# A change to a kernel

A Trainium2 kernel in raw Bass. Each change is traced through the code before it is run; then its result is given, and at the end why.

## The inputs

From the reference program:

~~~python
D_MODEL = 1024
BATCH = 1
SEQ = 512
DEPTH = 2
GRID_W = 64
CTX_LEN = 256
EPS = 1e-6
FOURIER_HEADS = 4
FOURIER_HEAD_DIM = D_MODEL // 8
FOURIER_WIDTH = FOURIER_HEADS * FOURIER_HEAD_DIM
HEAD_DIM = 64
N_Q_HEADS = (D_MODEL // 2) // HEAD_DIM
N_KV_HEADS = 2
GQA_GROUP = N_Q_HEADS // N_KV_HEADS
ATTN_WIDTH = N_Q_HEADS * HEAD_DIM
KV_WIDTH = N_KV_HEADS * HEAD_DIM
Q_END = FOURIER_WIDTH + ATTN_WIDTH
IN_WIDTH = Q_END + 2 * KV_WIDTH
MIX_WIDTH = FOURIER_WIDTH + ATTN_WIDTH
WINDOW = 128
BLOCK = 128
ROPE_THETA = 10000.0
POOL_WINDOWS = (2, 4, 8, 16)
POOL_GROUP = D_MODEL // len(POOL_WINDOWS)
FFN_HIDDEN = ((-(-8 * D_MODEL // 3)) + 255) // 256 * 256
N_EVEN = (DEPTH + 1) // 2
N_ODD = DEPTH // 2
DEPTH_2 = 1
MEM_LEN = 256
NSA_HEADS = 8
NSA_KV_HEADS = 2
NSA_GROUP = NSA_HEADS // NSA_KV_HEADS
SB_HEADS = 8
MIX_WIDTH_2 = (NSA_HEADS + SB_HEADS) * HEAD_DIM
CMP_LEN = 32
CMP_STRIDE = 16
CMP_HIDDEN = 256
SEL_BLOCK = 64
SEL_TOPK = 16
WINDOW_2 = 512
Q_BLOCK = 128
def setup_inputs(seed=0):
    out = dict(first_inputs(seed))
    for name, value in second_inputs(seed + 1).items():
        if name != "x":
            out[name + "_2"] = value
    return out
def setup_inputs(seed=0):
    import zlib
    import numpy as np
    out = dict(_drawn_inputs(seed))
    spreads = {}
    factors = {'ctx': 3.263,
     'norm_mix_g': 3.261,
     'attn_sink': 64.0,
     'nsa_q_norm_2': 8.0,
     'nsa_kc_norm_2': 8.0,
     'nsa_ks_norm_2': 8.0,
     'nsa_kw_norm_2': 8.0,
     'cmp_pos_k_2': 8.0,
     'cmp_pos_v_2': 3.285,
     'mem_x_norm_2': 8.0,
     'mem_kv_norm_2': 8.0,
     'mem_q_norm_2': 8.0,
     'mem_k_norm_2': 8.0,
     'ffn2_norm_2': 3.237}
    for name, (base, spread) in spreads.items():
        noise = np.random.default_rng([zlib.crc32(name.encode()), seed]).standard_normal(out[name].shape)
        drawn = base * np.exp(spread * noise) if base else spread * noise
        out[name] = __import__('jax').numpy.asarray(drawn.astype(out[name].dtype))
    for name, factor in factors.items():
        out[name] = (out[name] * factor).astype(out[name].dtype)
    return out
~~~

## The kernel

This version passes the check below. Parts that the changes do not touch are left out, as marked.

~~~python
from contextlib import ExitStack
import numpy as np
import concourse.bass as bass
from concourse import mybir
ALU = mybir.AluOpType
ACT = mybir.ActivationFunctionType
AXX = mybir.AxisListType.X
F32 = mybir.dt.float32
F32R = mybir.dt.float32r
BF16 = mybir.dt.bfloat16
I32 = mybir.dt.int32
P = 128
T = 512
# ... lines 14 to 19 left out
SLOT = 2048
NEG = -1e30
EPS = 1e-6
# ... lines 23 to 31 left out
CST = {"ident": 0, "ones": 128, "bd": 256, "eps": 384, "one": 385, "freq": 386, "valid": 387, "zero": 388, "half": 389, "pick": 390, "sign1": 394, "sign2": 396}
NCST = 398
# ... lines 34 to 50 left out
    def up(self, *keys):
        return self._raise(1, keys)
# ... lines 53 to 58 left out
        self.kind, self.src, self.tag = kind, src, tag
# ... lines 60 to 65 left out
        src = A["ada_w"][layer, k * 256:(k + 1) * 256, j * 1024:(j + 1) * 1024]
# ... lines 67 to 120 left out
def program(nc, A, out, tables):
    ctx = ExitStack()
    with ctx:
        def signal(name):
            return Signal(ctx.enter_context(nc.semaphore(name)), tables.setdefault(name, {}))
        MM, ST, SC, PT, AO = (signal(n) for n in ("pe_product", "pe_statistic", "pe_scores", "pe_turned", "pe_attended"))
        WHI, AX, AE, EX, AF = (signal(n) for n in ("act_weight_hi", "act_split", "act_copied", "act_exp", "act_function"))
        WLO, VX, VE, VS, VA, VF = (signal(n) for n in ("dve_weight_lo", "dve_split", "dve_copied", "dve_softmax",
                                                       "dve_modulation", "dve_result"))
# ... lines 130 to 136 left out
        def sb(name, shape, dt=F32, stack=ctx):
            return stack.enter_context(nc.sbuf_tensor(name, shape, dt))
# ... lines 139 to 141 left out
        pb = [ps[:, i * 512:(i + 1) * 512] for i in range(8)]
# ... lines 143 to 147 left out
        raw = [sbr(f"raw{i}", [P, SLOT]) for i in range(2)]
        acc = sbr("acc", [P, 1024])
        vec = sbr("vec", [P, NVEC])
        cst = sbr("cst", [P, NCST])
# ... lines 152 to 158 left out
        tmp = [sbr(f"tmp{i}", [P, 512]) for i in range(4)]
        ssum = sbr("ssum", [P, 512])
        sm = sbr("sm", [P, 2, 16])
        hs = sbr("hs", [P, 6, 8])
# ... lines 163 to 168 left out
        part = ExitStack()
# ... lines 170 to 176 left out
        part = ExitStack()
# ... lines 178 to 210 left out
        q2 = sb("q2", [P, 4, T], F32, second)
        ksT = sb("ksT", [P, 2, T], F32, second)
        kwT = sb("kwT", [P, 2, T], F32, second)
# ... lines 214 to 216 left out
        rcol = sb("rcol", [P, 4], F32, second)
# ... lines 218 to 220 left out
        kcC = sb("kcC", [P, 2 * NCMP], F32, second)
        vcC = sb("vcC", [32, 256], F32, second)
        hid = sb("hid", [P, 2, 2 * NCMP], F32, second)
        part = ExitStack()
        kcr = sb("kcr", [P, 2, T], F32, part)
        kb = sb("kb", [P, 16, 2 * NCMP], F32, part)
        kbh = sb("kbh", [P, 16, 2 * NCMP], F32R, part)
        kbl = sb("kbl", [P, 16, 2 * NCMP], F32R, part)
# ... lines 229 to 234 stand in the diff
        pr2 = sb("pr2", [P, 2, 4, T], F32, part)
        pt2 = sb("pt2", [P, 2, 4 * T], F32, part)
        part.close()
        second.close()
        part = ExitStack()
        qm = sb("qm", [P, 2, T], F32, part)
        pr3 = sb("pr3", [P, 2, 4, LC], F32, part)
        pt3 = sb("pt3", [P, 2, 2 * T], F32, part)
# ... lines 243 to 248 left out
        gq8, eh = cf[:, 0:1], hs[:, 5, 0:4]
# ... lines 250 to 252 left out
        ident = cst[:, 0:128]
        def v_(name, c=0, w=1):
            return vec[:, VEC[name][0] + c:VEC[name][0] + c + w]
        def k_(name):
            return cst[:, CST[name]:CST[name] + 1]
# ... lines 258 to 268 left out
        before = {c: chunks[i - 1] for i, c in enumerate(chunks) if i}
# ... lines 270 to 277 left out
        def act_weights(e, u):
            while at["act"] < len(worder) and worder[at["act"]] <= u:
# ... lines 280 to 284 left out
                e.copy(wh[k % 2][:, 0:n], raw[i % 2][:, 0:n]).then_inc(*WHI.up(i))
# ... lines 286 to 291 left out
        def pool_unit(e, i):
            layer, j, k = units[i].tag
            e.wait_ge(*RAW[i % 2][i])
            for kk in range(2):
                w = raw[i % 2][:, kk * 1024:(kk + 1) * 1024]
# ... lines 297 to 300 left out
                else:
                    e.tensor_scalar(w, w, col, None, ALU.mult).then_inc(*GA.up(("row", i, kk)))
                    e.wait_ge(*GA["row", i, kk])
                    e.tensor_tensor(acc[:, :], acc[:, :], w, ALU.add).then_inc(
                        *GA.up((i, kk), *([i, ("sum", layer, j, k)] if kk else [])))
        def dve_units(e, u):
            while at["dve"] <= u:
# ... lines 308 to 316 left out
                elif units[i].kind == "ada":
                    layer, j, k = units[i].tag
                    e.wait_ge(*RAW[i % 2][i])
                    for kk in range(2):
# ... lines 321 to 327 left out
                        else:
                            e.wait_ge(*(VA[i, 0] if kk else rows_summed(max(p for p in range(i) if units[p].kind == "ada"), 1)))
                            e.scalar_tensor_tensor(out=acc[:, :], in0=w, scalar=col, in1=acc[:, :], op0=ALU.mult,
                                                   op1=ALU.add).then_inc(*VA.up((i, kk), *([i, ("sum", layer, j, k)] if kk else [])))
# ... lines 332 to 367 left out
        def pe_modulation(e, layer, j, bank=7):
# ... lines 369 to 374 left out
        def dve_modulation(e, layer, j, bank=7):
            e.wait_ge(*MM["ada", layer, j])
            e.transpose(pb[bank][:, 256:512], pb[bank][:, 0:256]).then_inc(*VA.up(("turned", layer, j)))
            e.wait_ge(*VA["turned", layer, j])
            e.tensor_tensor(ada[layer][:, j * 8:j * 8 + 8], pb[bank][:, 256:512:32], v_("ab1" if layer else "ab0", j * 8, 8),
                            ALU.add).then_inc(*VA.up(("m", layer, j)))
# ... lines 381 to 395 left out
        def pe_proj(e, bank, u, col, src_h, src_l, stage=None, nk=NC, k0=0, start=True, stop=True, n=T, kw=0):
# ... lines 397 to 422 left out
        def pe_sums(e, key, src, heads, n, at=0):
# ... lines 424 to 427 left out
            m.then_inc(*ST.up(("sums", key)))
        def act_root(e, key, i, heads, n, mean, at=0):
            nb = (n + P - 1) // P
            w = P if nb > 1 else n
            e.wait_ge(*ST["sums", key])
            e.activation(hs[0:w, i, 0:nb * heads], pb[7][0:w, at:at + nb * heads], ACT.Sqrt,
                         bias=cst[0:w, CST["eps"]:CST["eps"] + 1], scale=1.0 / mean).then_inc(*AF.up(("root", key)))
        def dve_token_term(e, stage):
            e.wait_ge(*(AF["root", stage] if stage == 3 else ST["sums", stage]))
            e.tensor_scalar(eh, pb[7][:, 0:4], EPS / D, EPS * EPS, ALU.mult, ALU.add).then_inc(*VF.up(("token term", stage)))
        def dve_head_mean(e, key, i, stage):
            e.wait_ge(*ST["sums", key])
            e.wait_ge(*VF["token term", stage])
            e.scalar_tensor_tensor(out=hs[:, i, :].rearrange("p (b h) -> p b h", h=2),
                                   in0=pb[7][:, 8 * i:8 * i + 8].rearrange("p (b h) -> p b h", h=2), scalar=1.0 / 64,
                                   in1=eh.unsqueeze(2).broadcast_to([P, 4, 2]), op0=ALU.mult, op1=ALU.add).then_inc(
                                       *VF.up(("mean", key)))
        def act_head_root(e, key, i):
            e.wait_ge(*VF["mean", key])
            e.activation(hs[:, i, :], hs[:, i, :], ACT.Sqrt).then_inc(*AF.up(("root", key)))
        def act_head_in(e, key, bank, dst, sq):
            e.wait_ge(*MM["in2", key])
            e.activation(tmp[sq][:, :], pb[bank], ACT.Square).then_inc(*AF.up(("square", key)))
            e.copy(dst, pb[bank]).then_inc(*AE.up(("raw", key)))
        def dve_inverse(e, key, i, heads, n):
            nb = (n + P - 1) // P
            w = P if nb > 1 else n
            h = hs[0:w, i, 0:nb * heads]
            e.wait_ge(*AF["root", key])
            e.reciprocal(h, h).then_inc(*VF.up(("inverse", key)))
        def pe_spread(e, key, i, heads, n, bank, o=0):
# ... lines 459 to 465 left out
            m.then_inc(*ST.up(("spread", key)))
        def act_squares(e, key, src, n, ready, tmp_free, ssum_free):
            e.wait_ge(*ready)
            for c in range(NC):
                if c == 0:
                    if ssum_free:
                        e.wait_ge(*ssum_free)
                    e.activation(ssum[:, 0:n], src[:, c, 0:n], ACT.Square).then_inc(*AF.up(("square", key, c)))
                else:
                    if c > 2:
                        e.wait_ge(*VF["square", key, c - 2])
                    elif tmp_free:
                        e.wait_ge(*tmp_free)
                    e.activation(tmp[2 + c % 2][:, 0:n], src[:, c, 0:n], ACT.Square).then_inc(*AF.up(("square", key, c)))
        def dve_squares(e, key, n):
            for c in range(1, NC):
                e.wait_ge(*AF["square", key, c])
                if c > 1:
                    e.wait_ge(*VF["square", key, c - 1])
                e.tensor_tensor(ssum[:, 0:n], ssum[:, 0:n], tmp[2 + c % 2][:, 0:n], ALU.add).then_inc(*VF.up(("square", key, c)))
# ... lines 486 to 493 left out
        def dve_norm(e, key, src, n, factor, shift, dh, dl, bank):
# ... lines 495 to 499 left out
            e.wait_ge(*ST["spread", key])
# ... lines 501 to 516 left out
        def dve_head_scaled(e, key, src, gain, n, bank=6):
            e.wait_ge(*ST["spread", key])
            e.scalar_tensor_tensor(out=src, in0=src, scalar=gain, in1=pb[bank][:, 0:n], op0=ALU.mult,
                                   op1=ALU.mult).then_inc(*VF.up(("normed", key)))
        def pe_head_spread(e, key, i, n, bank=6):
            e.wait_ge(*VF["inverse", key])
            pe_spread(e, key, i, 2, n, bank)
        def pe_rope(e, key, rot, src, n=T, bank=5):
            e.matmul(pb[bank][:, 0:n], rot, src, start=True, stop=True).then_inc(*ST.up(("rot", key)))
        def dve_rope(e, key, i, src, cos, sin, scale, n=T, bank=5):
            e.wait_ge(*ST["rot", key])
            e.scalar_tensor_tensor(out=tmp[i][:, 0:n], in0=pb[bank][:, 0:n], scalar=scale, in1=sin, op0=ALU.mult,
                                   op1=ALU.mult).then_inc(*VF.up(("rotated", key)))
            e.scalar_tensor_tensor(out=src, in0=src, scalar=scale, in1=cos, op0=ALU.mult, op1=ALU.mult).then_inc(
                *VF.up(("rope a", key)))
            e.wait_ge(*VF["rope a", key])
            e.tensor_tensor(src, src, tmp[i][:, 0:n], ALU.add).then_inc(*VF.up(("rope", key)))
        def dve_rope_landed(e, key, i, src, other, landed, cos, sin, scale, name):
# ... lines 535 to 538 left out
            e.scalar_tensor_tensor(out=src, in0=src, scalar=scale, in1=cos, op0=ALU.mult, op1=ALU.mult).then_inc(
                *VF.up(("rope a", key)))
            e.wait_ge(*VF["rope a", key])
            e.tensor_tensor(src, src, tmp[i][:, :], ALU.add).then_inc(*VF.up(("rope", key)))
# ... lines 543 to 577 left out
        def dve_max(e, J):
            for g in range(J.heads):
# ... lines 580 to 583 left out
                else:
                    e.tensor_reduce(m, ps[:, o:o + J.width], AXX, ALU.max).then_inc(*VS.up((J.name, "raw max", J.n, g)))
                    e.wait_ge(*VS[J.name, "raw max", J.n, g])
# ... lines 587 to 599 left out
        def dve_scale(e, J):
            nh = J.heads
            rs, es = sm[:, J.par, 4:4 + nh], sm[:, J.par, 8:8 + nh]
            if J.sink is not None:
                e.wait_ge(*EX[J.name, "sink", J.n, nh - 1])
                e.tensor_tensor(rs, rs, es, ALU.add).then_inc(*VS.up((J.name, "sum", J.n)))
# ... lines 606 to 608 left out
            e.reciprocal(rs, rs).then_inc(*VS.up((J.name, "inverse", J.n)))
            e.wait_ge(*VS[J.name, "inverse", J.n])
# ... lines 611 to 621 left out
        def pe_turn(e, J, banks=(4, 5, 7)):
            e.wait_ge(*VS[J.name, "diagonal", J.n])
            for k, group in score_groups(J):
                if k >= len(banks):
                    e.wait_ge(*turned(J, k - len(banks)))
                bank = pb[banks[k % len(banks)]]
# ... lines 628 to 669 left out
        def dve_residual(e, stage, c, bank, coef):
            e.wait_ge(*MM[stage, "out", c])
            e.scalar_tensor_tensor(out=xT[:, c, :], in0=pb[bank], scalar=coef, in1=xT[:, c, :], op0=ALU.mult,
                                   op1=ALU.add).then_inc(*VF.up((stage, "residual", c)))
        def act_square(e, stage, c):
# ... lines 675 to 677 left out
            if c > 2:
                e.wait_ge(*VF["square", stage, c - 2])
            dst = ssum if c == 0 else tmp[2 + c % 2]
            e.activation(dst[:, :], xT[:, c, :], ACT.Square).then_inc(*AF.up(("square", stage, c)))
        def dve_square(e, stage, c):
            if c:
                e.wait_ge(*AF["square", stage, c])
                if c > 1:
                    e.wait_ge(*VF["square", stage, c - 1])
                e.tensor_tensor(ssum[:, :], ssum[:, :], tmp[2 + c % 2][:, :], ALU.add).then_inc(*VF.up(("square", stage, c)))
        def act_split_x(e, key, c, gain, dh=xh):
            e.activation(dh[:, c, :], xT[:, c, :], ACT.Identity, scale=gain).then_inc(*AX.up((key, c)))
        def dve_split_x(e, key, c, gain, dh=xh, dl=xl):
# ... lines 691 to 904 left out
            e.tensor_tensor(x[:, :, 0:256], x[:, :, 0:256], x[:, :, 256:512], ALU.add).then_inc(*VF.up(("sums", n)))
# ... lines 906 to 1118 left out
        def pe_mix_out(e, name, stage):
            for n in range(4):
                u = of[name, n]
                e.wait_ge(*WLO[u])
                for cc in range(2):
# ... lines 1124 to 1127 left out
                    pe_proj(e, c % 2, u, cc * P, xh, xl, stage if c == 0 else None, NC - k0, k0, k0 == 0, kw=k0).then_inc(
# ... lines 1129 to 1147 left out
        GATE_BANK, GATE_COPY = (5, 4), (tmp[3], ssum)
# ... lines 1149 to 1165 left out
        def act_gate_copy(e, f, i):
            e.wait_ge(*(ST["sums", NORMED[f][0]] if i else VF["square", "out", 7] if f == 1 else GP["square", "pool", 5]))
# ... lines 1168 to 1178 left out
        def pe_first_gates(e, f):
# ... lines 1180 to 1188 left out
            if f == 1:
                e.wait_ge(*VF["square", stage, 7])
                pe_sums(e, stage, ssum, 1, T)
            pe_proj(e, GATE_BANK[0], u, 0, *gained[f], ("pre", f)).then_inc(*MM.up((f, 0)))
            if f == 2:
                e.wait_ge(*AF["square", "pool", 7])
                e.wait_ge(*GP["square", "pool", 5])
# ... lines 1196 to 1200 left out
            m.then_inc(*ST.up(("turned", "shift", f)))
            e.wait_ge(*VF["inverse", stage])
            pe_spread(e, stage, 1, 1, T, 6)
            pe_proj(e, GATE_BANK[1], u, P, *gained[f]).then_inc(*MM.up((f, 1), ("w", u)))
        def pe_pool_sums(e):
# ... lines 1206 to 1208 left out
            m.then_inc(*ST.up(("sums", "pool")))
# ... lines 1210 to 1214 left out
        def dve_shifted(e, f):
            e.wait_ge(*ST["turned", "shift", f])
# ... lines 1217 to 1219 left out
        def pe_ffn(e, f, stage):
            for g in range(NF // 2):
# ... lines 1222 to 1225 left out
                elif g == 0:
# ... lines 1227 to 1230 left out
                    if f == 4:
                        e.wait_ge(*VF["square", "memory", 7])
# ... lines 1233 to 1241 left out
                for cc in range(2):
# ... lines 1243 to 1250 left out
                    if i == 0 and f == 4:
                        e.wait_ge(*VF["inverse", "memory"])
# ... lines 1253 to 1319 left out
        def dve_gate(e, f, i):
# ... lines 1321 to 1326 left out
            src, roots = (GATE_COPY[i][:, :], pb[6]) if f < 3 else (pb[i % 2], rsx)
            e.tensor_tensor(tmp[i % 2][:, :], src, roots, ALU.mult).then_inc(*VF.up(("gate", f, i)))
        def dve_ffn(e, f, coef, each):
            for g in range(NF // 2):
# ... lines 1331 to 1344 left out
                if g == 0 and f == 4:
                    e.wait_ge(*ST["spread", "memory"])
                    e.tensor_copy(rsx, pb[6]).then_inc(*VF.up("roots"))
                    e.wait_ge(*VF["roots"])
# ... lines 1349 to 1359 left out
                    e.tensor_tensor(t, pb[2 + cc], t, ALU.mult).then_inc(*VF.up(("up", f, i)))
# ... lines 1361 to 1434 left out
        def pe_pool(e):
# ... lines 1436 to 1441 left out
            e.wait_ge(*VF["square", 1, 7])
# ... lines 1443 to 1453 left out
        def act_pool_square(e, c):
# ... lines 1455 to 1457 left out
            if 2 < c < 6:
                e.wait_ge(*GP["square", "pool", c - 2])
            dst = ssum if c == 0 else tmp[2 + c % 2] if c < 6 else tmp[c - 6]
            e.activation(dst[:, :], xT[:, c, :], ACT.Square).then_inc(*AF.up(("square", "pool", c)))
# ... lines 1462 to 1472 left out
        def dve_pool(e):
# ... lines 1474 to 1481 left out
            e.tensor_tensor(cf[:, 40:48], ada[1][:, 16:24], v_("pscale", 0, 8), ALU.mult).then_inc(*VF.up("pool gains"))
            dve_inverse(e, 1, 0, 1, T)
            e.wait_ge(*AE["pool", "shift", 1])
            e.wait_ge(*VF["inverse", 1])
# ... lines 1486 to 1501 left out
        def pool_squares(e, stage, parts, n=NC - 1):
            for c in range(1, n):
                e.wait_ge(*AF["square", stage, c])
                if c > 1:
                    e.wait_ge(*GP["square", stage, c - 1])
                e.tensor_tensor(ssum[:, :], ssum[:, :], parts[c % 2], ALU.add).then_inc(*GP.up(("square", stage, c)))
        def act_both(e, c):
# ... lines 1509 to 1512 left out
            e.activation(dst, xT[:, c, :], ACT.Square, scale=v_("fin", c)).then_inc(*AF.up(("ss2", c)))
            act_split_x(e, "n3", c, cf[:, c:c + 1])
        def dve_both(e, c):
            if c:
# ... lines 1517 to 1519 left out
                e.tensor_tensor(ss2, ss2, tmp[c % 2][:, :], ALU.add).then_inc(*VF.up(("ss2", c)))
            dve_split_x(e, "n3", c, cf[:, c:c + 1])
        def pe_both_sums(e):
            e.wait_ge(*VF["square", 2, 7])
# ... lines 1524 to 1526 left out
            m.then_inc(*ST.up("both sums"))
        def act_both_root(e):
            h, h2 = hs[:, 2, 0:4], hs[:, 2, 4:8]
            e.wait_ge(*ST["both sums"])
            e.activation(h, pb[7][:, 0:4], ACT.Sqrt, bias=k_("eps"), scale=1.0 / D).then_inc(*AF.up("root first"))
            e.wait_ge(*VF["second mean"])
            e.activation(h2, h2, ACT.Sqrt, bias=k_("eps")).then_inc(*AF.up("root second"))
        def dve_both_inverse(e):
            h, h2 = hs[:, 2, 0:4], hs[:, 2, 4:8]
            e.wait_ge(*AF["root first"])
            e.reciprocal(h, h).then_inc(*VF.up("inverse first"))
            e.wait_ge(*VF["inverse first"])
            e.scalar_tensor_tensor(out=h2, in0=pb[7][:, 4:8], scalar=1.0 / D, in1=h, op0=ALU.mult, op1=ALU.mult).then_inc(
                *VF.up("second half mean"))
            e.wait_ge(*VF["second half mean"])
            e.tensor_tensor(h2, h2, h, ALU.mult).then_inc(*VF.up("second mean"))
            e.wait_ge(*AF["root second"])
            e.reciprocal(h2, h2).then_inc(*VF.up("inverse second"))
            e.wait_ge(*VF["inverse second"])
            e.tensor_tensor(h2, h2, h, ALU.mult).then_inc(*VF.up("inverse both"))
        def pe_both_spread(e):
            e.wait_ge(*VF["inverse both"])
            pe_spread(e, "second", 2, 1, T, 6, o=4)
            pe_spread(e, "first", 2, 1, T, 5)
        def dve_both_spread(e):
            e.wait_ge(*ST["spread", "second"])
            e.tensor_copy(rsx, pb[6]).then_inc(*VF.up("both roots"))
            e.wait_ge(*ST["spread", "first"])
            for c in range(NC):
                e.scalar_tensor_tensor(out=xT[:, c, :], in0=xT[:, c, :], scalar=v_("fin", c), in1=pb[5], op0=ALU.mult,
                                       op1=ALU.mult).then_inc(*VF.up(("final", c)))
            e.wait_ge(*VF["both roots"])
        def pe_head_sums(e, key, sq, at, free, n=T):
# ... lines 1560 to 1565 stand in the diff
        def pe_cmp(e, z, k):
            u = of["cmp", z, k]
            hi, lo = halves(u)
            e.wait_ge(*WLO[u])
            if k == 0:
                e.wait_ge(*VX["blocks", z])
            for kk in range(8):
                m = mm3(e, pb[3][0:2 * NCMP, 0:256], kbh[:, 8 * k + kk, :], kbl[:, 8 * k + kk, :], hi[:, kk, :], lo[:, kk, :],
                        k == 0 and kk == 0, k == 1 and kk == 7)
            m.then_inc(*MM.up(("w", u), *([("cmp", z)] if k else [])))
        def pe_cmp_turn(e, z):
            e.wait_ge(*AF["gelu", z])
            for f in range(2):
                m = e.transpose(pb[3][:, f * 64:f * 64 + 2 * NCMP], hidt[0:2 * NCMP, f * P:(f + 1) * P],
                                cst[0:2 * NCMP, 0:2 * NCMP])
            m.then_inc(*ST.up(("turned", "hid", z)))
        def pe_w_in(e):
            u = of["q2", 0]
            e.wait_ge(*WLO[u])
            e.wait_ge(*VF[3, "residual", 5])
            pe_proj2(e, (0, 1), u, xh, xl, "n4", [("in2", "q0"), ("in2", "q1")])
            e.wait_ge(*VF["square", 3, 7])
            pe_sums(e, 3, ssum, 1, T)
# ... lines 1589 to 1600 stand in the diff
                for b in range(4):
                    m = e.matmul(pb[bank][:, b * P:(b + 1) * P], sel[rows33, b * P:(b + 1) * P], src, start=True, stop=True)
                m.then_inc(*ST.up(("angles", z)))
            u = of["q2", 2]
# ... lines 1605 to 1644 stand in the diff
                m = mm3(e, pb[0][0:24, :], hi[:, k, P:P + 24], lo[:, k, P:P + 24], xh[:, k, :], xl[:, k, :], k == 0, k == NC - 1)
            m.then_inc(*MM.up(("in2", "gates"), ("w", u)))
            e.wait_ge(*AE["raw", "kw"])
            e.wait_ge(*AE["hid", 0])
            e.wait_ge(*LAND["w2c"]["w2c"])
            for f in range(2):
                m = e.matmul(pb[1][:, 0:2 * NCMP], w2c[:, 0, f, :], hid[:, f, :], start=f == 0, stop=f == 1)
            m.then_inc(*MM.up(("in2", "kc")))
            e.wait_ge(*VE["scaled", "vw"])
            e.wait_ge(*AE["values", "vs"])
            pe_values(e, "vw", tmp[0], T, 4)
            pe_cmp(e, 1, 0)
            n = 2 * NCMP
            for s, name in enumerate(("sq", "sk")):
                for y in range(2):
                    u = of[name, y]
                    sides = name == "sq" and y == 1
                    if not sides:
                        e.wait_ge(*WLO[u])
                    for cc in range(2):
# ... lines 1665 to 1667 left out
                        if name == "sq" and c == 0:
                            e.wait_ge(*VE["scaled", "gates"])
                        elif name == "sq" and c == 1:
# ... lines 1671 to 1673 left out
                        else:
                            e.wait_ge(*VE["sq", 2 + c])
                        pe_proj(e, cc, u, cc * P, xh, xl).then_inc(*MM.up(("in2", name, c), *([("w", u)] if cc else [])))
                        if name == "sq" and c == 0:
                            pe_head_sums(e, "kc", 0, 0, VF["mean", "kw"], n)
                        elif name == "sq" and c == 1:
                            for b in range(4):
                                m = e.transpose(pb[2][:, b * 24:(b + 1) * 24], tmp[1][0:24, b * P:(b + 1) * P], cst[0:24, 0:24])
                            m.then_inc(*ST.up(("turned", "gates")))
                            e.wait_ge(*VF["normed", "kw"])
                            pe_head_spread(e, "kc", 3, n)
                        elif name == "sq" and c == 2:
# ... lines 1686 to 1688 left out
                    if name == "sq" and y == 0:
                        pe_cmp(e, 1, 1)
                    elif name == "sq":
# ... lines 1692 to 1699 left out
            for tb in range(4):
                e.wait_ge(*(AF["sigmoid"], AE["hid", 1], AE["values", "vw"], AE["sv", (0, 0)])[tb])
# ... lines 1702 to 1713 left out
        def act_late_values(e, tb):
            e.wait_ge(*MM["sv", 1, tb])
            e.activation(vsb[:, tb, 256:512], late_values(tb), ACT.Identity, scale=rcol[:, tb:tb + 1]).then_inc(
# ... lines 1717 to 1725 left out
        def act_hid(e, z):
            e.wait_ge(*ST["turned", "hid", z])
            if z:
                e.wait_ge(*MM["in2", "kc"])
            e.copy(hid[:, :, :], pb[3][:, 0:128].rearrange("p (f n) -> p f n", f=2)[:, :, 0:2 * NCMP]).then_inc(
                *AE.up(("hid", z)))
        def act_w_in(e):
            n = 2 * NCMP
            act_ahead(e, of["q2", 0])
            act_head_in(e, "q0", 0, q2[:, 0, :], 0)
            act_head_in(e, "q1", 1, q2[:, 1, :], 1)
# ... lines 1737 to 1761 stand in the diff
            act_hid(e, 0)
            act_ahead(e, of["cmp", 1, 0])
            e.wait_ge(*MM["in2", "kc"])
            e.copy(kcC[:, :], pb[1][:, 0:n]).then_inc(*AE.up("kc"))
            e.wait_ge(*AE["kc"])
            e.wait_ge(*ST["turned", "vw"])
            e.activation(tmp[0][:, 0:n], kcC[:, :], ACT.Square).then_inc(*AF.up(("square", "kc")))
            act_values(e, "vw", pb[4], T, v2w)
            act_ahead(e, of["sq", 0])
            act_root(e, "kc", 3, 2, n, 64)
            e.wait_ge(*ST["turned", "gates"])
            e.activation(gts[:, :, :], pb[2][:, 0:96].rearrange("p (a b) -> p a b", a=4), ACT.Sigmoid).then_inc(*AF.up("sigmoid"))
            act_weight_sides(e, of["sq", 1])
            act_gelu(e, 1)
            act_ahead(e, of["sq", 1])
# ... lines 1777 to 1782 left out
            for tb in range(4):
                e.wait_ge(*MM["sv", 0, tb])
                e.activation(vsb[:, tb, 0:256], pb[2 + tb % 3][:, 0:256], ACT.Identity,
                             scale=rcol[:, tb:tb + 1]).then_inc(*AE.up(("sv", (0, tb))))
# ... lines 1787 to 1789 left out
        def dve_angles(e):
# ... lines 1791 to 1796 left out
            pi = float(np.float32(3.1415925))
# ... lines 1798 to 1800 left out
            step(e.tensor_scalar(ang, ang, cst[rows33, CST["freq"]:CST["freq"] + 1], None, ALU.mult))
            for parts in turns():
                last()
                step(e.tensor_scalar(ni, ang, float(parts[0]), None, ALU.mult))
                last()
                step(e.tensor_copy(nf, ni))
                for p in parts[1:]:
                    last()
                    step(e.scalar_tensor_tensor(out=ang, in0=nf, scalar=-float(p), in1=ang, op0=ALU.mult, op1=ALU.add))
# ... lines 1810 to 1812 left out
            step(e.tensor_scalar(nf, ang, float(np.pi / 2), None, ALU.add))
            last()
            step(e.tensor_scalar(an[rows33, 3, :], nf, pi, float(-2 * np.pi), ALU.is_gt, ALU.mult))
            last()
            step(e.tensor_tensor(nf, nf, an[rows33, 3, :], ALU.add))
            last()
            e.tensor_scalar(nf, nf, pi, -pi, ALU.min, ALU.max).then_inc(*VF.up("angles"))
        def dve_compressed(e, z, key):
            e.wait_ge(*MM["in2", key])
            e.tensor_tensor(kcr[:, z, :], pb[z], rsm[:, :], ALU.mult).then_inc(*VF.up(("compressed", z)))
        def dve_blocks(e, z):
            e.wait_ge(*VF["compressed", z])
            for j in range(2):
                rows = slice(j * 64, (j + 1) * 64)
                for par in range(2):
                    for half in range(2):
# ... lines 1829 to 1832 left out
                        m = e.tensor_tensor(dst, src[:, par], pe, ALU.add)
# ... lines 1834 to 1839 left out
        def dve_stick_in(e, name, c):
            e.wait_ge(*MM["in2", name, c])
            if name == "sq":
                e.scalar_tensor_tensor(out=qsT[:, c, :], in0=pb[c % 2], scalar=0.125, in1=rsm[:, :], op0=ALU.mult,
                                       op1=ALU.mult).then_inc(*VE.up((name, c)))
            else:
                e.tensor_tensor(ksbT[:, c, :], pb[c % 2], rsm[:, :], ALU.mult).then_inc(*VE.up((name, c)))
        def dve_scaled(e, key, dst, src, factor, free):
            e.wait_ge(*MM["in2", key])
            e.wait_ge(*free)
            e.tensor_tensor(dst, src, factor, ALU.mult).then_inc(*VE.up(("scaled", key)))
        second_rope = {"q0": (q2[:, 0, :], 0, 2), "q1": (q2[:, 1, :], 1, 3), "q2": (q2[:, 2, :], 2, 2), "q3": (q2[:, 3, :], 3, 3),
                       "ks": (ksT[:, 0, :], 0, 2), "kw": (kwT[:, 0, :], 1, 3)}
        def pool_second_pairs(e, key):
            src, slot, _ = second_rope[key]
            e.wait_ge(*VF["normed", key])
# ... lines 1856 to 1858 left out
                for to, by in ((o, o + 8), (o + 8, o)):
                    e.dma_start(pairs2[to:to + 8, slot, :], src[by:by + 8]).then_inc(
                        *PAIRS[slot].landed((key, to), *([key] if to == 72 else [])))
        def dve_second_rope(e, key):
            src, slot, i = second_rope[key]
            dve_rope_landed(e, key, i, src, pairs2[:, slot, :], PAIRS[slot][key], C2, S2, 0.125 if key[0] == "q" else 1.0,
                            "sign2")
        def dve_w_in(e):
# ... lines 1867 to 1897 stand in the diff
            dve_second_rope(e, "q1")
# ... lines 1899 to 1918 stand in the diff
            dve_ahead(e, of["sq", 0])
            dve_inverse(e, "kc", 3, 2, n)
            dve_stick_in(e, "sq", 0)
            dve_head_scaled(e, "kc", kcC[:, :], v_("gkc"), n)
            dve_stick_in(e, "sq", 1)
            dve_weight_sides(e, of["sq", 1])
            dve_ahead(e, of["sq", 1])
            for j in range(2):
                dve_rope(e, ("kc", j), 2 + j, kcC[:, j * NCMP:(j + 1) * NCMP], C2[:, 31:T:16], S2[:, 31:T:16], 1.0, NCMP, 5 + 2 * j)
            dve_stick_in(e, "sq", 2)
            dve_stick_in(e, "sq", 3)
# ... lines 1930 to 1935 left out
        def pool_positions(e):
            e.wait_ge(*ST["both sums"])
# ... lines 1938 to 1942 left out
        def pool_w_in(e):
# ... lines 1944 to 1950 left out
            e.wait_ge(*ST["angles", 1])
# ... lines 1952 to 1955 left out
            for key, dst in (("ks", ksT), ("kw", kwT)):
# ... lines 1957 to 1960 left out
        def nsa_jobs():
            jobs, k = [], 0
            for i in range(4):
                for j in range(2):
                    for br in range(3):
                        def scores(g, i=i, j=j, br=br):
                            h = 4 * j + g
                            r = slice((h % 2) * 64, (h % 2) * 64 + 64)
                            q = q2[r, h // 2, i * P:(i + 1) * P]
                            if br == 0:
                                return [(q, kcC[r, j * NCMP:(j + 1) * NCMP], 0, NCMP)]
                            kk = (ksT if br == 1 else kwT)[r, 0 if h % 2 == j else 1, :]
# ... lines 1973 to 2032 left out
        def act_stick_logs(e, n):
            e.wait_ge(*EX["abs", n])
            e.activation(ze[n % 2], ze[n % 2], ACT.Exp, scale=-1.0).then_inc(*EX.up(("small", n)))
            e.wait_ge(*EX["small", n])
            e.activation(ze[n % 2], ze[n % 2], ACT.Ln, bias=k_("one")).then_inc(*EX.up(("log", n)))
        def dve_stick_logs(e, n):
# ... lines 2039 to 2046 left out
            e.scalar_tensor_tensor(out=zs[par], in0=stick_scores(n), scalar=0.0, in1=ze[par], op0=ALU.max, op1=ALU.add).then_inc(
# ... lines 2048 to 2052 left out
            if i == 3:
                e.tensor_tensor(u[:, :, P:2 * P], z[:, :, 2 * P:3 * P], z[:, :, 3 * P:4 * P], ALU.add).then_inc(
                    *VS.up(("stick", "later", n)))
                e.wait_ge(*VS["stick", "later", n])
                e.tensor_tensor(u[:, :, 0:P], z[:, :, P:2 * P], u[:, :, P:2 * P], ALU.add).then_inc(*VS.up(*last))
            else:
                e.tensor_tensor(u[:, :, 0:P], z[:, :, 2 * P:3 * P], z[:, :, 3 * P:4 * P], ALU.add).then_inc(*VS.up(*last))
        def pe_stick_sums(e, n):
            par = n % 2
            e.wait_ge(*VS["stick", "sums", n])
# ... lines 2063 to 2117 left out
        def pe_second_attention(e):
            e.wait_ge(*LAND["ksT"]["ksT"])
            e.wait_ge(*LAND["kwT"]["kwT"])
# ... lines 2121 to 2219 left out
        def pe_memory(e):
# ... lines 2221 to 2223 left out
            e.wait_ge(*VF["square", "out2", 7])
# ... lines 2225 to 2227 left out
            pe_proj(e, 3, u, P, nh, nl, nk=4, k0=4, kw=4, start=False).then_inc(*MM.up(("in2", "qm1"), ("w", u)))
# ... lines 2229 to 2231 left out
            e.wait_ge(*VF["normed", "qm0"])
# ... lines 2233 to 2260 left out
        def act_memory(e):
# ... lines 2262 to 2278 left out
            for c in range(NC):
# ... lines 2280 to 2283 left out
                if c > 2:
                    e.wait_ge(*GP["square", "memory", c - 2])
                dst = tmp[2 + c % 2] if c else ssum
                e.activation(dst[:, :], xT[:, c, :], ACT.Square).then_inc(*AF.up(("square", "memory", c)))
        def dve_memory(e):
            e.tensor_scalar(gq8, v_("gmq"), 0.125, None, ALU.mult).then_inc(*VF.up("gain"))
# ... lines 2290 to 2293 left out
            e.wait_ge(*AE["raw", "qm0"])
# ... lines 2295 to 2297 left out
            e.wait_ge(*AE["raw", "qm1"])
# ... lines 2299 to 2319 left out
            e.wait_ge(*AF["square", "memory", 7])
            e.wait_ge(*GP["square", "memory", 6])
            e.tensor_tensor(ssum[:, :], ssum[:, :], tmp[3][:, :], ALU.add).then_inc(*VF.up(("square", "memory", 7)))
# ... lines 2323 to 2374 left out
        def _(e):
# ... lines 2376 to 2391 left out
            e.tensor_tensor(cf[:, 0:8], v_("fin", 0, 8), v_("n1", 0, 8), ALU.mult).then_inc(*VF.up("first gains"))
# ... lines 2393 to 2425 left out
def constants():
    f = np.float32
    r = np.arange(P)
    cst = np.zeros((P, NCST), f)
# ... lines 2430 to 2437 left out
    cst[:32, CST["freq"]] = np.tile(freq, 4)
# ... lines 2439 to 2532 left out
~~~

## The check

Each version is built for the chip and then run in the instruction-level simulator with its race detector on. The run must end, and the outputs must be finite and agree with the reference within bounds. A version can fail by a data race, a semaphore race, a deadlock, NaN or inf, wrong values, a read of memory that it has not written, or a refusal by the build. The simulator fills memory that was never written with NaN and refuses most reads of bytes that still belong to an earlier tile.

## Change 1, to the kernel above

~~~diff
--- before.py
+++ after.py
@@ -229,6 +229,7 @@
         rsm = sb("rsm", [P, T], F32, part)
         sel = sb("sel", [P, T], F32, part)
         hidt = sb("hidt", [P, 256], F32, part)
+        eht = sb("eht", [P, T], F32, part)
         pairs2 = sb("pairs2", [P, 4, T], F32, part)
         part.close()
         part = ExitStack()
@@ -1560,6 +1561,24 @@
             e.wait_ge(*free)
             e.wait_ge(*AF["square", key])
             pe_sums(e, key, tmp[sq], 2, n, at)
+        def pe_head_totals(e, key, sq, bank):
+            e.wait_ge(*AF["square", key])
+            e.matmul(pb[bank], cst[:, CST["bd"]:CST["bd"] + P], tmp[sq][:, :], start=True, stop=True).then_inc(
+                *ST.up(("sums", key)))
+        def dve_head_totals(e, key, sq, bank):
+            e.wait_ge(*ST["sums", key])
+            e.scalar_tensor_tensor(out=tmp[sq][:, :], in0=pb[bank], scalar=1.0 / 64, in1=eht[:, :], op0=ALU.mult,
+                                   op1=ALU.add).then_inc(*VF.up(("mean", key)))
+        def act_head_totals(e, key, sq):
+            e.wait_ge(*VF["mean", key])
+            e.activation(tmp[sq][:, :], tmp[sq][:, :], ACT.Sqrt).then_inc(*AF.up(("root", key)))
+        def dve_head_factors(e, key, sq, src, gain):
+            e.wait_ge(*AF["root", key])
+            e.reciprocal(tmp[sq][:, :], tmp[sq][:, :]).then_inc(*VF.up(("inverse", key)))
+            e.wait_ge(*VF["inverse", key])
+            e.wait_ge(*AE["raw", key])
+            e.scalar_tensor_tensor(out=src, in0=src, scalar=gain, in1=tmp[sq][:, :], op0=ALU.mult, op1=ALU.mult).then_inc(
+                *VF.up(("normed", key)))
         def pe_rope2(e, key, src, n=T, normed=None, bank=5):
             e.wait_ge(*VF["normed", normed or key])
             pe_rope(e, key, b2("rot"), src, n, bank)
@@ -1589,12 +1608,9 @@
             u = of["q2", 1]
             e.wait_ge(*WLO[u])
             pe_proj(e, 2, u, 0, xh, xl).then_inc(*MM.up(("in2", "q2")))
-            pe_head_sums(e, "q0", 0, 8, VF["token term", 3])
-            pe_head_sums(e, "q1", 1, 16, VF["token term", 3])
             pe_proj(e, 3, u, P, xh, xl).then_inc(*MM.up(("in2", "q3"), ("w", u)))
-            e.wait_ge(*VF["inverse", 3])
+            e.wait_ge(*AF["root", 3])
             pe_spread(e, 3, 0, 1, T, 6)
-            pe_head_sums(e, "q2", 2, 24, VF["mean", "q1"])
             e.wait_ge(*LAND["sel"]["sel"])
             for z, src, bank in ((0, ang, 4), (1, nf, 5)):
                 e.wait_ge(*AF["sin", z])
@@ -1605,40 +1621,39 @@
             e.wait_ge(*WLO[u])
             e.wait_ge(*AE["raw", "q0"])
             pe_proj(e, 0, u, 0, xh, xl).then_inc(*MM.up(("in2", "kc raw")))
-            pe_head_sums(e, "q3", 3, 32, VF["mean", "q2"])
-            e.wait_ge(*VF["roots in"])
-            pe_head_spread(e, "q0", 1, T, 6)
+            e.wait_ge(*AF["token terms"])
+            pe_head_totals(e, "q0", 0, 6)
             e.wait_ge(*AE["angles", 0])
-            pe_head_spread(e, "q1", 2, T, 4)
+            pe_head_totals(e, "q1", 1, 4)
             e.wait_ge(*AE["raw", "q1"])
             pe_proj(e, 1, u, P, xh, xl).then_inc(*MM.up(("in2", "vc raw"), ("w", u)))
             e.wait_ge(*AE["angles", 1])
-            pe_head_spread(e, "q2", 3, T, 5)
+            pe_head_totals(e, "q2", 2, 5)
             e.wait_ge(*AE["raw", "q2"])
-            pe_head_spread(e, "q3", 4, T, 2)
+            pe_head_totals(e, "q3", 3, 2)
             u = of["ks"]
             e.wait_ge(*WLO[u])
             e.wait_ge(*VF["compressed", 0])
             pe_proj(e, 0, u, 0, xh, xl).then_inc(*MM.up(("in2", "ks")))
             e.wait_ge(*VF["normed", "q3"])
             pe_proj(e, 2, u, P, xh, xl).then_inc(*MM.up(("in2", "vs"), ("w", u)))
-            pe_head_sums(e, "ks", 0, 8, VF["normed", "q3"])
+            e.wait_ge(*VF["normed", "q3"])
+            pe_head_totals(e, "ks", 0, 6)
             e.wait_ge(*AE["raw", "q3"])
             pe_cmp(e, 0, 0)
             e.wait_ge(*VE["scaled", "vs"])
             pe_values(e, "vs", tmp[1], T, 4)
-            pe_head_spread(e, "ks", 1, T, 6)
             u = of["kw"]
             e.wait_ge(*WLO[u])
             e.wait_ge(*VF["compressed", 1])
             pe_proj(e, 1, u, 0, xh, xl).then_inc(*MM.up(("in2", "kw"), ("w", u)))
             pe_cmp(e, 0, 1)
-            pe_head_sums(e, "kw", 1, 16, VF["mean", "ks"])
+            e.wait_ge(*VF["mean", "ks"])
+            pe_head_totals(e, "kw", 1, 6)
             u = of["vw"]
             e.wait_ge(*WLO[u])
             pe_proj(e, 2, u, 0, xh, xl).then_inc(*MM.up(("in2", "vw")))
             pe_cmp_turn(e, 0)
-            pe_head_spread(e, "kw", 2, T, 6)
             e.wait_ge(*AE["raw", "ks"])
             hi, lo = halves(u)
             for k in range(NC):
@@ -1737,25 +1752,27 @@
             act_root(e, 3, 0, 1, T, D)
             act_ahead(e, of["q2", 1])
             act_head_in(e, "q2", 2, q2[:, 2, :], 2)
-            act_head_root(e, "q0", 1)
-            act_head_root(e, "q1", 2)
+            e.wait_ge(*VF["roots in"])
+            e.activation(eht[:, :], pb[6], ACT.Square, scale=float(np.sqrt(EPS))).then_inc(*AF.up("token terms"))
             act_head_in(e, "q3", 3, q2[:, 3, :], 3)
-            act_head_root(e, "q2", 3)
             for z, dst, bank in ((0, S2, 4), (1, C2, 5)):
                 e.wait_ge(*ST["angles", z])
                 e.copy(dst[:, :], pb[bank]).then_inc(*AE.up(("angles", z)))
             act_ahead(e, of["q2", 2])
-            act_head_root(e, "q3", 4)
+            for c in range(4):
+                act_head_totals(e, f"q{c}", c)
             act_blocks(e, 0)
             act_ahead(e, of["ks"])
+            e.wait_ge(*VF["normed", "q0"])
             act_head_in(e, "ks", 0, ksT[:, 0, :], 0)
-            act_head_root(e, "ks", 1)
+            act_head_totals(e, "ks", 0)
             act_ahead(e, of["cmp", 0, 0])
             act_values(e, "vs", pb[4], T, v2s)
             act_ahead(e, of["kw"])
+            e.wait_ge(*VF["normed", "q1"])
             act_head_in(e, "kw", 1, kwT[:, 0, :], 1)
             act_ahead(e, of["cmp", 0, 1])
-            act_head_root(e, "kw", 2)
+            act_head_totals(e, "kw", 1)
             act_blocks(e, 1)
             act_gelu(e, 0)
             act_ahead(e, of["vw"])
@@ -1867,31 +1884,23 @@
             n = 2 * NCMP
             gq = v_("gq")
             dve_ahead(e, of["q2", 0])
-            dve_token_term(e, 3)
-            dve_inverse(e, 3, 0, 1, T)
-            e.wait_ge(*VF["inverse", 3])
-            e.tensor_copy(rcol[:, :], hs[:, 0, 0:4]).then_inc(*VF.up("root columns"))
             dve_ahead(e, of["q2", 1])
-            e.wait_ge(*ST["sums", "q1"])
-            for c in range(2):
-                dve_head_mean(e, f"q{c}", 1 + c, 3)
-            for c in range(2):
-                dve_inverse(e, f"q{c}", 1 + c, 2, T)
             e.wait_ge(*ST["spread", 3])
-            e.tensor_copy(rsm[:, :], pb[6]).then_inc(*VF.up("roots in"))
-            dve_head_mean(e, "q2", 3, 3)
-            dve_inverse(e, "q2", 3, 2, T)
+            e.reciprocal(rsm[:, :], pb[6]).then_inc(*VF.up("roots in"))
+            e.reciprocal(rcol[:, :], hs[:, 0, 0:4]).then_inc(*VF.up("root columns"))
             dve_ahead(e, of["q2", 2])
             dve_compressed(e, 0, "kc raw")
-            dve_head_mean(e, "q3", 4, 3)
-            dve_head_scaled(e, "q0", q2[:, 0, :], gq, T, 6)
-            dve_inverse(e, "q3", 4, 2, T)
-            dve_head_scaled(e, "q1", q2[:, 1, :], gq, T, 4)
+            dve_head_totals(e, "q0", 0, 6)
+            dve_head_totals(e, "q1", 1, 4)
             dve_blocks(e, 0)
+            for c in range(2):
+                dve_head_factors(e, f"q{c}", c, q2[:, c, :], gq)
             dve_compressed(e, 1, "vc raw")
+            dve_head_totals(e, "q2", 2, 5)
+            dve_head_totals(e, "q3", 3, 2)
+            for c in range(2, 4):
+                dve_head_factors(e, f"q{c}", c, q2[:, c, :], gq)
             dve_blocks_low(e, 0)
-            dve_head_scaled(e, "q2", q2[:, 2, :], gq, T, 5)
-            dve_head_scaled(e, "q3", q2[:, 3, :], gq, T, 2)
             e.wait_ge(*AE["angles", 1])
             dve_second_rope(e, "q0")
             dve_ahead(e, of["ks"])
@@ -1899,20 +1908,18 @@
             dve_second_rope(e, "q2")
             dve_second_rope(e, "q3")
             dve_scaled(e, "vs", tmp[1][:, :], pb[2], rsm[:, :], ST["sums", "q1"])
-            dve_head_mean(e, "ks", 1, 3)
-            dve_inverse(e, "ks", 1, 2, T)
+            dve_head_totals(e, "ks", 0, 6)
             dve_ahead(e, of["cmp", 0, 0])
-            dve_head_scaled(e, "ks", ksT[:, 0, :], v_("gks"), T)
+            dve_head_factors(e, "ks", 0, ksT[:, 0, :], v_("gks"))
             dve_ahead(e, of["kw"])
             dve_blocks(e, 1)
             dve_ahead(e, of["cmp", 0, 1])
             dve_second_rope(e, "ks")
-            dve_head_mean(e, "kw", 2, 3)
-            dve_inverse(e, "kw", 2, 2, T)
+            dve_head_totals(e, "kw", 1, 6)
             dve_blocks_low(e, 1)
             dve_ahead(e, of["vw"])
             dve_scaled(e, "vw", tmp[0][:, :], pb[2], rsm[:, :], ST["sums", "ks"])
-            dve_head_scaled(e, "kw", kwT[:, 0, :], v_("gkw"), T)
+            dve_head_factors(e, "kw", 1, kwT[:, 0, :], v_("gkw"))
             dve_scaled(e, "gates", tmp[1][0:24, :], pb[0][0:24, :], rsm[0:24, :], ST["sums", "kw"])
             dve_ahead(e, of["cmp", 1, 0])
             dve_second_rope(e, "kw")
~~~

### Trace

1. Hunks in order.
 - New `eht` [P,512] F32, between `hidt` and `pairs2`.
 - Four helpers: a [128,512] head total by a `bd` matmul, then mean, root, reciprocal and scaling, in place in `tmp[sq]`.
 - PE: head sums (bank 7) and spreads become `pe_head_totals` in banks 6, 4, 5, 2 (q0 to q3) and 6 (ks, kw). `pe_spread(e, 3, ...)` now waits on `AF["root", 3]`.
 - ACT: head roots become `token terms` and `act_head_totals`; waits on `normed` q0 and q1 are added.
 - DVE: the token term, means and inverses go. `rsm` and `rcol` become reciprocals, and the totals/factors calls are interleaved.

2. Space. The part holds `kcr` 4096, three `kb*` at 16·62·4 = 3968 each (11904; NCMP is 31, since CMP_LEN 32 and stride 16 over 512 give 31), `rsm` 2048, `sel` 2048, `hidt` 1024, `eht` 2048 and `pairs2` 8192: 31360 bytes. The next part on the same base holds `pr2` 16384 + `pt2` 16384 = 32768. The peak is not raised.

3. Does moving `pairs2` by 2048 bytes, or placing `eht` inside `pt2`'s range, expose a reuse? The last `eht` read is `dve_head_totals(e, "kw", 1, 6)`, and the last `pairs2` read is the kw rope, later on DVE. `pe_second_attention` waits on `LAND["kwT"]`, which follows kw's processing, before scores can feed `pt2`. Looking the other way, `eht` is first written after `AF["root", 3]`, hence after the stage-3 residuals. The earlier tenants of those bytes are not printed.

4. Arithmetic. Bank 6 now holds the root r = sqrt(ms + EPS), spread over partitions. `rsm` = 1/r as before. `eht` = (sqrt(EPS)·r)² = EPS·ms + EPS², equal to the old `EPS / D, EPS * EPS` token term. The head mean is total/64 + `eht`, then root, reciprocal, times gain and raw: the same formula. The filling of `bd` is left out; it is 128 columns wide (256 to 384). The 1/64 factor matches the old mean if it holds ones in 64-blocks, as its name suggests.

5. Operands. The matmul is fp32 128×128 by 128×512, filling one bank. `scalar_tensor_tensor` takes one PSUM input (`pb[bank]`) and one SBUF input (`eht`). The Trainium skill's PSUM page permits one PSUM tensor input on VectorE. All start at partition 0.

6. Is `rsm` visible to the first `dve_compressed`? The old code had `dve_inverse(e, "q2", 3, 2, T)` between them, an indirect wait past `roots in`. That is gone, and the skill's VectorE page warns that queue order does not make a same-engine read-after-write safe. `dve_compressed(e, 0, "kc raw")` waits on `MM["in2","kc raw"]`. PE waits on `WLO[u]` of unit q2,2 before that product. The low part depends on the ACT high part (`pe_cmp` reads `hi` after only `WLO`, so `WLO` carries it). ACT makes the next unit, ks, at `act_ahead(e, of["q2", 2])`, after `e.wait_ge(*VF["roots in"])`, and DVE waits on that unit's `WHI` in its own `dve_ahead(e, of["q2", 2])`, before `dve_compressed(e, 0, "kc raw")`. The chain roots in → `WHI` of ks → read closes it.

7. `rcol` reads `hs[:, 0, 0:4]` after `ST["spread", 3]`, which PE raised after `AF["root", 3]`. The removed `inverse` wait guarded an in-place reciprocal that no longer exists.

8. Bank 6. PE writes the spread; DVE reads it for `rsm`; ACT reads it after `roots in`; PE overwrites with q0 totals after `AF["token terms"]`. DVE and ACT do not overlap there. ks totals wait on `normed q3`, after DVE's q0 read. kw totals wait on `VF["mean", "ks"]`. kc's spread waits on `VF["normed", "kw"]`.

9. Banks 4, 5, 2. q1 totals follow `AE["angles", 0]`, q2 totals `AE["angles", 1]`, q3 totals `AE["raw", "q2"]`. Releases: vs waits on `normed q3` for bank 2. `pe_values` vs writes bank 4 after `VE["scaled","vs"]`, later on DVE than the q1 mean. Bank 5 is next needed by the kc rope, after `normed kc`.

10. `tmp` lifetimes. In place, `tmp[0]` goes ACT square → PE → DVE mean → ACT root → DVE reciprocal and use, each link with its own wait. ACT's ks square waits on `normed q0`. `tmp[1]` is taken by `dve_scaled` vs after the q1 factors; may ACT's kw square land on it while PE is transposing vs? `act_values(e, "vs", ...)` and `MM["in2","kw"]`, issued after `pe_values`, both stand before that square. `dve_scaled` vw into `tmp[0]` and gates into `tmp[1]` come after the DVE factor calls that read them. PE's read is covered by `ST["sums", ...]`, still raised under those keys.

11. `tmp[2]` and `tmp[3]` hold q2 and q3 factors, and the q0 and q1 ropes write them. Both factor calls precede the ropes on DVE, and `blocks_low` with its waits lies between. `AE["angles", 1]` adds nothing new. The rope needs `PAIRS`, which Pool issues from `normed q0`; that alone does not cover the q2 factors. ACT's `act_blocks(e, 0)` comes after root q3. This is a read followed by a write on the strictly FIFO VectorE queue, not a read of fresh data.

12. Cycles, first half. ACT at `roots in` needs spread 3, which needs root 3 (already issued) and q2, q3 products (units ready). DVE at mean q0 needs PE past token terms. Factors q0/q1 need roots, which ACT makes before blocking on mean q2. PE's q2 and q3 totals need vc raw, angles, ACT's squares and raw copies. ACT's `act_blocks(0)` needs blocks 0, already before the factors on DVE. No loop.

13. Cycles, second half. PE ks needs `compressed 0` and the low weights, both made on DVE before the q0 rope. vs needs `normed q3`, before that rope too. ks totals need ACT's square, whose gate `normed q0` is past. `cmp 0,0` weights come before root ks on ACT and mean ks on DVE. kw weights come after root ks on ACT and mean ks on DVE, both fed by totals issued before `pe_cmp(e, 0, 0)`. `cmp 0,1` weights need `act_values` vs, fed after `cmp 0,0`. kw totals follow `cmp 0,1`, whose weights DVE makes before waiting on them. `act_blocks(1)` follows root kw, and DVE's `blocks_low(1)` follows mean kw. The order runs out.

14. Remaining names. `mean kw`, `sums q1/ks/kw`, `normed kw`, `root columns` and `roots in` are still raised. Gone are `inverse 3`, `token term 3` and the head spreads; no printed line outside the diff waits on them, and left-out lines cannot be checked.

15. No fault was found. The riskiest new access is the first read of `rsm` after the interposed waits were removed; it is closed by `act_ahead(e, of["q2", 2])` standing after `e.wait_ge(*VF["roots in"])`. The forecast is a pass, with residual doubt on the contents of `bd` and on left-out waits.

Verdict before the run: it passes the check (chance of passing: 83 in 100).

### Result

The version failed with a data race.

~~~text
RaceCondition: Single-core race (core 0)
WRITE(tmp1) without proper synchronization with prior op READ(tmp1) which is DVE instruction #918, but this WRITE is only synchronized with DVE instructions through #917.
Prior Instruction I-4957 : DVE TensorScalarPtr wait:S[act_copied]>=65 out=[dt.float32@kwT_set:[[1024, 128], [1, 512]]] in=[dt.float32@kwT_set:[[1024, 128], [1, 512]], dt.float32@vec_set+203:[[278, 128], [1, 1]], dt.float32@tmp1_set:[[512, 128], [1, 512]]] op0=AluOpType.mult reverse0=False op1=AluOpType.mult reverse1=False apply_transpose=False is_tensor_scalar_addr=False is_scalar_tensor_tensor=True is_tensor_tensor_scan=False negate_second_output=False  update:S[dve_result]++1
Current Instruction I-4960 : DVE TensorTensor wait:S[pe_statistic]>=49 out=[dt.float32@tmp1_set:[[512, 24], [1, 512]]] in=[dt.float32@ps_set:[[4096, 24], [1, 512]], dt.float32@rsm_set:[[512, 24], [1, 512]]] op=AluOpType.mult  update:S[dve_copied]++1
~~~

## Trying a fix

The message names DVE #918, I-4957, as the reader: `dve_head_factors(e, "kw", 1, ...)` scales `kwT` with `tmp1` as its second tensor. The writer, I-4960, is the `dve_scaled` call for `gates`, into `tmp[1][0:24, :]`. It is synchronized with DVE only through #917, the reciprocal awaited as `inverse kw`. Its waits, `MM["in2", "gates"]` and `ST["sums", "kw"]` (`pe_statistic` 49), say nothing of #918. Before the change, `dve_head_scaled` read `pb[6]`, so only PE had to release `tmp[1]`; the change made DVE the last reader. Step 11 took FIFO order as enough for such a pair. The repair must wait for `normed kw`. That count also implies `sums kw`, which `dve_head_totals` awaited, so it can replace `free` here. Elsewhere a later DVE wait intervenes: `inverse q3` before the q0 rope, and rope waits before the q1 rope, vs and vw.

~~~diff
--- before.py
+++ after.py
@@ -1921,5 +1921,5 @@
             dve_scaled(e, "vw", tmp[0][:, :], pb[2], rsm[:, :], ST["sums", "ks"])
             dve_head_factors(e, "kw", 1, kwT[:, 0, :], v_("gkw"))
-            dve_scaled(e, "gates", tmp[1][0:24, :], pb[0][0:24, :], rsm[0:24, :], ST["sums", "kw"])
+            dve_scaled(e, "gates", tmp[1][0:24, :], pb[0][0:24, :], rsm[0:24, :], VF["normed", "kw"])
             dve_ahead(e, of["cmp", 1, 0])
             dve_second_rope(e, "kw")
~~~

`normed kw` is raised by the very instruction that reads `tmp1`, so the `gates` write is now ordered after it. PE's read stays covered by DVE's earlier wait in `dve_head_totals`. The awaited instruction stands before the wait on DVE, so no cycle arises, and no space changes. A second fault may lie later: the moved `pairs2` under `pt2`, a left-out reader of `rcol`, or the contents of `bd`. These leave some doubt, but a pass is likely. Chance of passing: 85 in 100.

The patched version passed the check.

The run confirms that the wait on `VF["normed", "kw"]` ends the reported race and that dropping `ST["sums", "kw"]` from this call leaves no other; the patched version was not run on a chip. The patch cures the fault. No part of the change is given up. The printed lines show no other place that needs mending.

## Why change 1 failed

The deciding rule, that a read by VectorE and its next write to the same bytes need a wait or an explicit drain between them, fits the message, which finds this pair without proper synchronization. Before the change `tmp[1]` held squares last read by PE, which `ST["sums", "kw"]` covered. The Trainium skill's VectorE page measures stale read-after-write without a wait; this pair is a write after a read, and neither version was run on a chip, so harm there is open.

The trace in hindsight. Step 10 went wrong: "`dve_scaled` vw into `tmp[0]` and gates into `tmp[1]` come after the DVE factor calls that read them." Program order was taken as protection; no wait was named for the read by DVE. `dve_scaled` prints its only waits, `MM["in2", key]` and `free`, and for gates neither covers the factors' read.

Step 11 made the same assumption, "a read followed by a write on the strictly FIFO VectorE queue". Its conclusion holds for another reason: `VF["inverse", "q3"]` is a later count than `normed q2`, which covers `tmp[2]`, and `VF["rope a", "q0"]` is later than `normed q3`, which covers `tmp[3]`.

Step 6 had cited the warning that queue order is not enough, but for fresh data only. Step 15 therefore named the wrong access as the riskiest.

To carry over. When a change gives a scratch buffer a new last reader, re-derive the "free" wait of its next writer, even if both are on one engine. Look between the two for a wait that implies that the reader has finished: on its own increment, on a later count of that same semaphore, or on another increment that is itself ordered after the reader.
